# A change to a kernel

A Trainium2 kernel in raw Bass. Each change is traced through the code before it is run; then its result is given, and at the end why.

## The inputs

From the reference program:

~~~python
D_MODEL = 1024
BATCH = 1
SEQ = 256
DEPTH = 2
DEC_BATCH = 1
DEC_SEQ = 256
PAST_LEN = 128
GRID_W = 64
Q_BLOCK = 128
ROPE_THETA = 10000.0
EPS = 1e-6
N_HEADS_A = 8
N_KV_HEADS_A = 2
HEAD_DIM_A = 64
N_HEADS_B = 8
QK_NOPE_DIM = 64
QK_ROPE_DIM = 32
V_DIM_B = 64
Q_LORA = 256
KV_LORA = 128
WIDTH_A = N_HEADS_A * HEAD_DIM_A
WIDTH_B = N_HEADS_B * V_DIM_B
D_MIX = WIDTH_A + WIDTH_B
KV_WIDTH_A = N_KV_HEADS_A * HEAD_DIM_A
D_IN = WIDTH_A + 2 * KV_WIDTH_A + Q_LORA + KV_LORA + QK_ROPE_DIM
D_FF = 2816
CONV_W = 3
N_MOD = 6
kernel_name = "hybrid_gqa_mla_convffn_encoder"
_drawn_inputs = setup_inputs
def setup_inputs(seed: int = 0) -> dict:
    key = jax.random.key(seed)
    ks = jax.random.split(key, 24)
    f32 = jnp.float32
    def nrm(k, shape, scale):
        return jax.random.normal(k, shape, f32) * scale
    def gain(k, shape):
        return 1.0 + 0.02 * jax.random.normal(k, shape, f32)
    return {
        "x_prompt": nrm(ks[0], (BATCH, SEQ, D_MODEL), 1.0),
        "x_sample": nrm(ks[1], (DEC_BATCH, DEC_SEQ, D_MODEL), 1.0),
        "c_prompt": nrm(ks[2], (BATCH, D_MODEL), 1.0),
        "c_sample": nrm(ks[3], (DEC_BATCH, D_MODEL), 1.0),
        "w_ada": nrm(ks[4], (DEPTH, D_MODEL, N_MOD * D_MODEL), 0.02),
        "b_ada": nrm(ks[5], (DEPTH, N_MOD * D_MODEL), 0.01),
        "g_attn": gain(ks[6], (DEPTH, D_MODEL)),
        "w_in": nrm(ks[7], (DEPTH, D_MODEL, D_IN), D_MODEL ** -0.5),
        "g_q_a": gain(ks[8], (DEPTH, HEAD_DIM_A)),
        "g_k_a": gain(ks[9], (DEPTH, HEAD_DIM_A)),
        "g_cq": gain(ks[10], (DEPTH, Q_LORA)),
        "w_uq": nrm(ks[11], (DEPTH, Q_LORA, N_HEADS_B * (QK_NOPE_DIM + QK_ROPE_DIM)), Q_LORA ** -0.5),
        "g_ckv": gain(ks[12], (DEPTH, KV_LORA)),
        "w_ukv": nrm(ks[13], (DEPTH, KV_LORA, N_HEADS_B * (QK_NOPE_DIM + V_DIM_B)), KV_LORA ** -0.5),
        "g_out_a": gain(ks[14], (DEPTH, WIDTH_A)),
        "g_out_b": gain(ks[15], (DEPTH, WIDTH_B)),
        "w_o": nrm(ks[16], (DEPTH, D_MIX, D_MODEL), D_MIX ** -0.5),
        "g_ffn": gain(ks[17], (DEPTH, D_MODEL)),
        "w_up": nrm(ks[18], (DEPTH, D_MODEL, 2 * D_FF), D_MODEL ** -0.5),
        "conv_w": nrm(ks[19], (DEPTH, CONV_W, 2 * D_FF), CONV_W ** -0.5),
        "conv_b": nrm(ks[20], (DEPTH, 2 * D_FF), 0.01),
        "w_down": nrm(ks[21], (DEPTH, D_FF, D_MODEL), D_FF ** -0.5),
        "g_final": gain(ks[22], (D_MODEL,)),
    }
def setup_inputs(seed=0):
    import zlib
    import numpy as np
    out = dict(_drawn_inputs(seed))
    spreads = {}
    factors = {'g_attn': 8.0,
     'g_q_a': 8.0,
     'g_k_a': 8.0,
     'g_cq': 8.0,
     'g_ckv': 6.842,
     'g_out_a': 7.082,
     'g_out_b': 7.209,
     'g_ffn': 5.532,
     'conv_b': 8.0,
     'g_final': 2.821}
    for name, (base, spread) in spreads.items():
        noise = np.random.default_rng([zlib.crc32(name.encode()), seed]).standard_normal(out[name].shape)
        drawn = base * np.exp(spread * noise) if base else spread * noise
        out[name] = __import__('jax').numpy.asarray(drawn.astype(out[name].dtype))
    for name, factor in factors.items():
        out[name] = (out[name] * factor).astype(out[name].dtype)
    return out
~~~

## The kernel

This version passes the check below. Parts that the changes do not touch are left out, as marked.

~~~python
from contextlib import ExitStack
import concourse.bass as bass
import numpy as np
from concourse import mybir
F32 = mybir.dt.float32
F32R = mybir.dt.float32r
ALU = mybir.AluOpType
ACT = mybir.ActivationFunctionType
AX_X = mybir.AxisListType.X
P = 128
D_MODEL = 1024
DEPTH = 2
SEQ = 256
NSEQ = 2
T = NSEQ * SEQ
TT = T // P
KD = D_MODEL // P
# ... lines 18 to 21 left out
HD = 64
# ... lines 23 to 25 left out
QK_B = NOPE + ROT
Q_LORA = 256
KV_LORA = 128
D_FF = 2816
FT = D_FF // P
N_MOD = 6
# ... lines 32 to 39 left out
SLOT = 1024
RING = 4
# ... lines 42 to 53 left out
SLOTS = _at
ROUNDS = SLOTS // RING
# ... lines 56 to 59 left out
PC_GCQ = PC_GOUT + KD
PC_GCKV = PC_GCQ + 2
PC_BADA = PC_GCKV + 1
PC_CW = PC_BADA + N_MOD * KD
PC_CB = PC_CW + 3 * 2 * FT
NPC = PC_CB + 2 * FT
SHIFT_A, SCALE_A, GATE_A, SHIFT_F, SCALE_F, GATE_F = range(N_MOD)
UNITS = [("a", s, p + 4 * g, g == 0) for s in range(NSEQ) for p in range(4) for g in range(2)]
# ... lines 68 to 87 stand in the diff
NORM_A_AT = 24
# ... lines 89 to 96 stand in the diff
    take("rstd1", 6)
    for c in range(len(CHUNKS)):
        for t in range(TT):
            take(("proj", c, t), t)
    for j in range(3):
        take(("lat", j), 4 + j)
    for s in range(4):
        for t in range(TT):
            take(("uq", s, t), t)
# ... lines 106 to 112 stand in the diff
        if i + 1 < NU and UNITS[i + 1][3]:
            take(("qt", i + 1), 4 + pairs % 2)
            pairs += 1
        if 0 <= i < NU:
            take(("s", i), i % 3)
        if 0 <= i - LAG_P < NU:
            take(("pt", i - LAG_P), 3)
        if 0 <= i - LAG_O < NU:
# ... lines 121 to 151 stand in the diff
        def sem(name):
            return ctx.enter_context(nc.semaphore(name))
        def put(name, shape, dt=F32, at=None):
            size = 4 * int(np.prod(shape[1:]))
            if at is None:
                at = base[0]
                base[0] += (size + 31) // 32 * 32
            return nc.alloc_sbuf_tensor_at(name, shape, dt, offset=at)
# ... lines 160 to 163 left out
        at_act = base[0]
        a_hi = put("a_hi", [P, 8, T], F32R)
        a_lo = put("a_lo", [P, 8, T], F32R)
        w_raw = put("w_raw", [P, RING, SLOT])
# ... lines 168 to 174 stand in the diff
        o_sb = put("o_sb", [P, TT, D_MODEL])
        rstd_diag = put("rstd_diag", [P, TT, P])
# ... lines 177 to 183 stand in the diff
        gfin = put("gfin", [P, KD])
        tab = put("tab", [P, 2, 2 * (HD + ROT)])
        ident = put("ident", [P, P])
        ones = put("ones", [P, P])
# ... lines 188 to 194 stand in the diff
        st_qk = put("st_qk", [P, 2, 40])
        st_o = put("st_o", [P, 2, 8])
# ... lines 197 to 206 left out
        ct_hi = put("ct_hi", [P, 3, T], F32R, at=at_act)
        ct_lo = put("ct_lo", [P, 3, T], F32R, at=at_act + 6144)
        prob = put("prob", [P, 3, 2, SEQ], at=at_act + 2048)
        prob_t = put("prob_t", [P, 2, 2, SEQ], at=at_act + 16384)
# ... lines 211 to 218 stand in the diff
        sq_qk = put("sq_qk", [P, TT, 4 * HD], at=at_o)
        rope_tmp = put("rope_tmp", [P, TT, 4 * HD], at=at_o + 4096)
        junk = put("junk", [P, 512], at=at_o + 14336)
        u_sb = put("u_sb", [P, 2, 2, T], at=at_proj)
        sil = put("sil", [P, 2, T], at=at_proj + 8192)
        af = put("af", [P, 2, T], at=at_proj + 12288)
        ps = ctx.enter_context(nc.psum_tensor("ps", [P, 8, 512], F32))
# ... lines 226 to 231 left out
        c_landed = sem("c_landed")
        shift0_landed = [sem(f"shift0_landed{k}") for k in range(2)]
        row_ready = sem("row_ready")
        loaded = sem("loaded")
        raw_landed = [sem(f"raw_landed{j}") for j in range(RING)]
        raw_free = sem("raw_free")
        hi_done = sem("hi_done")
        split_done = sem("split_done")
# ... lines 240 to 248 stand in the diff
        ssum_ready = sem("ssum_ready")
        diag_ready = sem("diag_ready")
# ... lines 251 to 286 left out
        def n_use(L, key):
            return USE[L][key][1]
        def wait_full(eng, L, key, plus=0):
            eng.wait_ge(full[bank(key)], n_use(L, key) + 1 + plus)
        def wait_free(eng, L, key, plus=0):
            n = n_use(L, key) + plus
            if type(n) is not int or n > 0:
                eng.wait_ge(free[bank(key)], n)
        def rot_view(ap, f):
# ... lines 296 to 301 stand in the diff
                sp.wait_ge(ada_used, 8 * n_vec + kt + 1)
                sp.dma_start(ada_raw[:, kt % 4, :], ada_slots[8 * n_vec + kt]).then_inc(ada_landed[kt % 4], 16)
            def load_round(L, r):
                for j in range(RING):
# ... lines 306 to 316 stand in the diff
                sp.dma_start(x[:, 4 * half:4 * half + 4, :], x_t[:, 4 * half:4 * half + 4, :]).then_inc(loaded, 16)
            sp.dma_start(par[:], params).then_inc(loaded, 16)
            sp.dma_start(gqk[:], g_qk).then_inc(loaded, 16)
            sp.dma_start(gfin[:], g_fin).then_inc(loaded, 16)
            sp.dma_start(tab[:], tables).then_inc(loaded, 16)
            sp.dma_start(ident[:], ident_d).then_inc(loaded, 16)
# ... lines 323 to 329 left out
            for k in range(KD):
                sp.wait_ge(y_done, k + 1)
                sp.dma_start(y_t[:, k, :], x[:, k, :]).then_inc(stored, 16)
            sp.wait_ge(stored, 16 * KD)
        @block.gpsimd
        def _(pool):
# ... lines 336 to 351 left out
            for L in range(DEPTH):
# ... lines 353 to 357 left out
                pool.wait_ge(free[bank(wait_b)], n_use(L, wait_b) + 1)
# ... lines 359 to 364 left out
                for t in range(TT):
                    nc.gpsimd.tensor_tensor(qb[:, t, :, NOPE:], qb[:, t, :, NOPE:],
                                            cos_b[:, t % 2:t % 2 + 1, :].broadcast_to([P, HEADS, ROT]), ALU.mult)
                    nc.gpsimd.tensor_copy(kb[:, t, :, NOPE:], kr_rot[:, t:t + 1, :].broadcast_to([P, HEADS, ROT]))
                nc.gpsimd.drain()
# ... lines 370 to 386 stand in the diff
        def _(pe):
            mm = nc.tensor.matmul
            pe.sem_inc(slot_free, RING - 1)
            def slot(L, s):
                pe.wait_ge(split_done, L * SLOTS + s + 1)
                return s % RING
            def product(out, stat, mov, first, last, release=0):
                hh = mm(out, stat[0], mov[0], start=first, stop=False)
                hl = mm(out, stat[0], mov[1], start=False, stop=False)
                if release >= 1:
                    hh.then_inc(slot_free, 1)
# ... lines 398 to 417 stand in the diff
            def norm_sums(L, half):
                n = 2 * L + half
                last_norm = L == DEPTH
                next_key = None if last_norm else [("proj", 0, 0), ("up", 0, 0, 0)][half]
                used = USES[6] if last_norm else n_use(L, f"norm{half + 1}")
                pe.wait_ge(ssum_ready, n + 1)
                if used > 0:
                    pe.wait_ge(free[6], used)
                for t in range(TT):
                    last = mm(ps[:, 6, t:t + 1], ssum[:, t * P:t * P + P], ones[:, 0:1], start=True, stop=True)
                last.then_inc(full[6], 1)
# ... lines 429 to 431 left out
                pe.wait_ge(free[6], used + 1)
# ... lines 433 to 435 left out
                last.then_inc(full[6], 1)
# ... lines 437 to 454 left out
            def down_tile(L, g, m, ks, release):
                key = ("down", g, m)
                n = GROUPS[g]
                j = slot(L, S_DOWN[g] + m)
                if 0 in ks:
                    wait_free(pe, L, key)
                for k in ks:
                    if m == 0:
                        pe.wait_ge(a_ready, L * FT + sum(GROUPS[:g]) + k + 1)
                    last = product(ps[:, bank(key), :], [r[:, j, k * P:k * P + P] for r in (w_hi, w_lo)],
                                   [r[:, k, :] for r in (a_hi, a_lo)], k == 0, k == n - 1, release * int(k == ks[0]))
                if n - 1 in ks:
                    last.then_inc(full[bank(key)], 1)
            pe.wait_ge(const_ready, 1)
            pe.wait_ge(c_ready, 1)
            for k in range(KD):
                if k % 4 == 0:
                    pe.wait_ge(shift0_landed[k // 4], 16)
                for b in range(2):
                    last = mm(ps[0:NSEQ, b, :], cact[:, k, :], shift0[:, k, b * 512:(b + 1) * 512], start=(k == 0),
                              stop=(k == KD - 1))
                    if k == KD - 1:
                        last.then_inc(full[b], 1)
            pe.wait_ge(loaded, 16 * N_LOADS)
            pe.wait_ge(row_ready, 1)
            for j in range(KD):
# ... lines 481 to 487 stand in the diff
                    if c == len(CHUNKS) - 1:
                        pe.wait_ge(lat_ready, L + 1)
                        for j in range(3):
# ... lines 491 to 493 left out
                            last.then_inc(full[4 + j], 1)
                    halves = [0, 0]
                    def part(k, t, first, last, release=0):
                        j = halves[k // 4]
                        w = [r[:, j, (k % 4) * width:(k % 4 + 1) * width] for r in (w_hi, w_lo)]
                        st = [r[:, k, t * P:t * P + P] for r in (h_hi, h_lo)]
# ... lines 500 to 511 left out
                    else:
                        for t in range(TT):
# ... lines 514 to 518 left out
                            last.then_inc(full[t], 1)
                width = 2 * QK_B
                for s in range(4):
# ... lines 522 to 524 left out
                    for t in range(TT):
# ... lines 526 to 530 left out
                        last.then_inc(full[t], 1)
                pe.wait_ge(ct_ready, 3 * L + 3)
                for s in range(2):
                    j = slot(L, S_UKV + s)
                    for t in range(TT):
# ... lines 536 to 542 stand in the diff
                    last = nc.tensor.transpose(ps[:, 7, t * P:t * P + P], proj[:, t, C_K:C_K + P], ident[:])
                last.then_inc(full[7], 1)
                for i in range(-1, NU + LAG_O):
                    if i + 1 < NU and UNITS[i + 1][3]:
                        group, s, h, _ = UNITS[i + 1]
# ... lines 548 to 559 left out
                        last.then_inc(full[b], 1)
# ... lines 561 to 563 left out
                    if 0 <= i < NU:
                        group, s, h, _ = UNITS[i]
# ... lines 566 to 570 left out
                        for q in range(2):
                            if group == "a":
                                o = 64 * (h // 4)
                                st, mv = qk_t[o:o + 64, buf, q * P:q * P + P], ka_t[o:o + 64, s * SEQ:(s + 1) * SEQ]
                            else:
                                st, mv = qk_t[0:QK_B, buf, q * P:q * P + P], qk_t[0:QK_B, buf, SEQ:2 * SEQ]
                            last = mm(ps[:, i % 3, q * SEQ:(q + 1) * SEQ], st, mv, start=True, stop=True)
                        last.then_inc(full[i % 3], 1)
                    if 0 <= i - LAG_P < NU:
# ... lines 580 to 587 left out
                        last.then_inc(full[3], 1)
                    if 0 <= i - LAG_O < NU:
                        u = i - LAG_O
                        group, s, h, _ = UNITS[u]
# ... lines 592 to 602 left out
                        last.then_inc(full[b], 1)
# ... lines 604 to 606 left out
                    output_transposes(L, k)
                for m in range(2):
# ... lines 609 to 620 stand in the diff
                    if g == 0:
                        peeled = 1
                        for k in range(KD):
                            pe.wait_ge(h_ready, 16 * L + 8 + k + 1)
                            for j in range(2):
                                key = ("up", 0, 0, j)
                                if k == 0:
                                    slot(L, S_UP[0] + j)
                                    wait_free(pe, L, key)
# ... lines 630 to 632 left out
                                if k == KD - 1:
                                    last.then_inc(full[bank(key)], 1)
                        for j in range(2, RING):
                            key = ("up", 0, 1, j - 2)
                            slot(L, S_UP[0] + j)
                            wait_free(pe, L, key)
# ... lines 639 to 641 left out
                            last.then_inc(full[bank(key)], 1)
                    with pe.Fori(peeled, n // 2) as it:
                        for e in range(2):
                            for half in range(2):
                                key = ("up", g, e, half)
                                pe.wait_ge(split_done, 4 * it + (L * SLOTS + S_UP[g] + 2 * e + half + 1))
                                wait_free(pe, L, key, it)
                                j = (S_UP[g] + 2 * e + half) % RING
                                for k in range(KD):
                                    last = product(ps[:, bank(key), :],
# ... lines 652 to 665 stand in the diff
        def _(act):
            A = nc.scalar.activation
# ... lines 668 to 672 left out
            def root_of_norm(n_full, n):
                act.wait_ge(full[6], n_full)
                A(root[:], ps[:, 6, 0:TT], ACT.Sqrt, bias=eps[:], scale=1.0 / D_MODEL)
                nc.scalar.drain()
                act.sem_inc(free[6], 1)
                act.sem_inc(root_ready, 1)
            def make_h(L, half):
                sh, sc = (SHIFT_A, SCALE_A) if half == 0 else (SHIFT_F, SCALE_F)
                act.wait_ge(mod_ready, max(ADA_NUMBER[(L, sc)], ADA_NUMBER.get((L, sh), 0)) + 2)
                for k in range(KD):
                    n = 16 * L + 8 * half + k
                    act.wait_ge(xn_ready, n + 1)
                    if n >= 2:
# ... lines 686 to 693 stand in the diff
                A(sq_x[:, n % 2, :], x[:, k, :], ACT.Square).then_inc(sq_ready, 1)
# ... lines 695 to 702 left out
            def stats(g, s):
                for t in (2 * s, 2 * s + 1):
                    A(junk_o[:], o_sb[:, t, 512 * g:512 * g + 512], ACT.Square, scale=512 ** -0.5,
                      accum_out=st_o[:, 0, 2 * t + g:2 * t + g + 1])
                    nc.scalar.drain()
            def group_root(g):
                A(st_o[:, 1, g::2], st_o[:, 0, g::2], ACT.Sqrt, bias=eps[:]).then_inc(o_root, 1)
            def output_hi(L, k):
# ... lines 711 to 718 stand in the diff
                if k >= 2:
                    act.wait_ge(sq_q, k - 1)
                square_x(k, k)
            for b in range(2):
                act.wait_ge(full[b], 1)
# ... lines 724 to 726 left out
            for b in range(2):
                act.sem_inc(free[b], 1)
            for s in range(3):
                split_hi(0, s)
            for L in range(DEPTH):
# ... lines 732 to 734 left out
                for c, (col, width) in enumerate(CHUNKS):
                    for t in range(TT):
                        wait_full(act, L, ("proj", c, t))
                        nc.scalar.copy(proj[:, t, col:col + width], ps[:, t, 0:width]).then_inc(free[t], 1)
                    if c == 1:
                        nc.scalar.drain()
                        for t in range(TT):
                            A(junk[:, 0:Q_LORA], proj[:, t, C_CQ:C_CQ + Q_LORA], ACT.Square, scale=Q_LORA ** -0.5,
                              accum_out=st_lat[:, 0, t:t + 1])
                            nc.scalar.drain()
                            A(junk[:, 0:KV_LORA], proj[:, t, C_CKV:C_CKV + KV_LORA], ACT.Square,
                              scale=KV_LORA ** -0.5, accum_out=st_lat[:, 0, 4 + t:5 + t])
                            nc.scalar.drain()
                        A(st_lat[:, 1, :], st_lat[:, 0, :], ACT.Sqrt, bias=eps[:]).then_inc(lat_sq, 1)
                    if c >= 2:
# ... lines 750 to 755 left out
                        A(qk_stat(1, h0, nh), qk_stat(0, h0, nh), ACT.Sqrt, bias=eps[:],
                          scale=1.0 / HD).then_inc(qk_root, 1)
                    if c == len(CHUNKS) - 2:
                        for j in range(3):
                            wait_full(act, L, ("lat", j))
                            A(ct_hi[:, j, :], ps[:, 4 + j, :], ACT.Identity,
                              scale=par[:, L, PC_GCQ + j:PC_GCQ + j + 1]).then_inc(ct_hi_ready, 1)
# ... lines 763 to 789 left out
                for i in range(-1, NU):
# ... lines 791 to 804 left out
                    if i >= 0:
# ... lines 806 to 809 left out
                        for q in range(2):
                            A(prob[:, i % 3, q, :], ps[:, i % 3, q * SEQ:(q + 1) * SEQ], ACT.Exp,
                              bias=nmx[:, i, q:q + 1], scale=d ** -0.5, accum_out=sme[:, i, q:q + 1])
# ... lines 813 to 815 left out
                        if i in STATS_AT_UNIT:
                            g, s = STATS_AT_UNIT[i]
                            key = ("o", 16 * g + 8 * s + 7)
# ... lines 819 to 842 left out
                for g, n in enumerate(GROUPS):
                    first = sum(GROUPS[:g])
                    with act.Fori(0, n // 2) as it:
                        for e in range(2):
                            tile = L * FT + first + e
                            for half in range(2):
                                ft = 2 * it + (half * FT + first + e)
                                key = ("up", g, e, half)
                                act.wait_ge(full[bank(key)], it + (n_use(L, key) + 1))
                                A(u_sb[:, e, half, :], ps[:, bank(key), :], ACT.Identity,
                                  bias=par[:, L, bass.ds(ft + PC_CB, 1)],
                                  scale=par[:, L, bass.ds(ft + (PC_CW + 2 * FT), 1)]).then_inc(mid_tap, 1)
                            act.wait_ge(taps_done, 2 * it + (tile + 1))
                            A(sil[:, e, :], u_sb[:, e, 1, :], ACT.Silu).then_inc(sil_ready, 1)
                            act.wait_ge(af_ready, 2 * it + (tile + 1))
                            nc.scalar.copy(a_hi[:, bass.ds(2 * it + e, 1), :], af[:, e:e + 1, :]).then_inc(a_hi_ready, 1)
# ... lines 859 to 876 left out
            root_of_norm(USES[6] + 1, 2 * DEPTH)
# ... lines 878 to 925 stand in the diff
                V.reciprocal(rstd[:], root[:])
                V.drain()
                for t in range(TT):
                    V.tensor_scalar(rstd_diag[:, t, :], ident[:], rstd[:, t:t + 1], None, ALU.mult)
                V.drain()
                dve.sem_inc(diag_ready, 1)
            def normalise(L, half):
                root_diagonals(2 * L + half)
                wait_full(dve, L, f"rstd{half + 1}")
# ... lines 935 to 939 left out
                for k in range(KD):
                    V.tensor_tensor(xn[:, k % 2, :], x[:, k, :], ps[:, 6, :], ALU.mult).then_inc(xn_ready, 1)
                    if k == KD - 1:
                        V.drain()
                        dve.sem_inc(free[6], 1)
# ... lines 945 to 956 left out
            def output_lo(L, k):
# ... lines 958 to 962 left out
                dve.sem_inc(free[k % 4], 1)
# ... lines 964 to 969 left out
            def update_x(L, key, k, v, plus=0, done=True):
                wait_full(dve, L, key, plus)
# ... lines 972 to 980 stand in the diff
                dve.sem_inc(free[bank(key)], 1)
# ... lines 982 to 999 stand in the diff
                    g = gqk[:, L, w:w + 1, :]
                    V.tensor_tensor(cg[:, w], cos_a, g.broadcast_to([P, 2, HD]), ALU.mult)
# ... lines 1002 to 1026 left out
                for n, (w, h0, nh) in enumerate(QK_BLOCKS, len(QK_BLOCKS) * L):
# ... lines 1028 to 1057 left out
                    if n % len(QK_BLOCKS) == 1:
                        for j in range(3):
                            dve.wait_ge(ct_hi_ready, 3 * L + j + 1)
                            V.scalar_tensor_tensor(out=ct_lo[:, j, :], in0=ps[:, 4 + j, :],
                                                   scalar=par[:, L, PC_GCQ + j:PC_GCQ + j + 1],
                                                   in1=ct_hi[:, j, :].bitcast(F32), op0=ALU.mult, op1=ALU.subtract)
                            V.drain()
                            dve.sem_inc(free[4 + j], 1)
# ... lines 1066 to 1073 stand in the diff
                        wait_full(dve, L, ("s", i))
                        V.tensor_reduce(out=mx[:, i, :], in_=ps[:, i % 3, :].rearrange("p (q k) -> p q k", q=2),
                                        op=ALU.max, axis=AX_X)
                        V.drain()
                        V.tensor_scalar(nmx[:, i, :], mx[:, i, :], -d ** -0.5, None, ALU.mult).then_inc(max_ready, 1)
                    if 0 <= i - LAG_P < NU:
# ... lines 1080 to 1086 left out
                        dve.sem_inc(free[3], 1)
                        dve.sem_inc(pt_ready, 1)
                    if 0 <= i - LAG_O < NU:
                        u = i - LAG_O
                        group, s, h, _ = UNITS[u]
# ... lines 1092 to 1094 left out
                        V.tensor_tensor(o_sb[:, 2 * s:2 * s + 2, col:col + HD],
                                        ps[:, b, 0:2 * HD].rearrange("p (q d) -> p q d", q=2),
                                        rin[:, u, :].rearrange("p (q o) -> p q o", o=1).broadcast_to([P, 2, HD]),
                                        ALU.mult).then_inc(free[b], 1)
# ... lines 1099 to 1102 left out
                for k in range(LAG_O - 1, KD // 2 - 1):
                    output_lo(L, k)
# ... lines 1105 to 1111 stand in the diff
                for m in range(KD):
                    update_x(L, ("wo", m), m, GATE_A)
                    if m >= 1:
                        add_square(n_sq + m - 1)
# ... lines 1116 to 1122 stand in the diff
                    def tile(i, quad):
                        e = i % 2
                        at = 4 * quad + (first + i)
                        for half in range(2):
                            key = ("up", g, i, half)
                            b = bank(key)
                            dve.wait_ge(mid_tap, 8 * quad + (2 * (L * FT + first + i) + half + 1))
# ... lines 1130 to 1137 left out
                            dve.sem_inc(free[b], 1)
# ... lines 1139 to 1144 left out
                        lo_at = bass.ds(4 * quad + i, 1)
                        V.tensor_tensor(a_lo[:, lo_at, :], af[:, e:e + 1, :], a_hi[:, lo_at, :].bitcast(F32),
                                        ALU.subtract).then_inc(a_ready, 1)
# ... lines 1148 to 1154 stand in the diff
                    n_sq = 2 * KD + 2 * KD * L
                    for m in range(KD):
                        update_x(L, ("down", g, m), m, GATE_F, done=g == len(GROUPS) - 1)
# ... lines 1158 to 1164 stand in the diff
            dve.wait_ge(full[6], USES[6] + 2)
# ... lines 1166 to 1172 stand in the diff
def QT_BUF(u):
    return _block_of(u) % 2
# ... lines 1175 to 1194 left out
def _pack(inp):
    f = {k: np.asarray(v) for k, v in inp.items()}
    xs = np.concatenate([f["x_prompt"].reshape(SEQ, D_MODEL), f["x_sample"].reshape(SEQ, D_MODEL)], 0)
# ... lines 1198 to 1206 stand in the diff
    order = []
    base_cq = wa + 2 * kva
    order += list(range(base_cq, base_cq + Q_LORA + KV_LORA + ROT))
# ... lines 1210 to 1226 left out
    up = by_column_tile(f["w_up"], KD)
# ... lines 1228 to 1235 left out
    par = [_columns(f["g_attn"], KD), _columns(f["g_ffn"], KD),
           _columns(f["g_out_a"], KD // 2), _columns(f["g_out_b"], KD // 2),
           _columns(f["g_cq"], 2), _columns(f["g_ckv"], 1), _columns(f["b_ada"], N_MOD * KD),
# ... lines 1239 to 1245 stand in the diff
    return {k: np.ascontiguousarray(v) for k, v in ins.items()}
def kernel(**inputs):
# ... lines 1248 to 1252 left out
    y = nc.dram_tensor("y_t", (P, KD, T), F32, kind="ExternalOutput").ap()
# ... lines 1254 to 1257 left out
~~~

## The check

Each version is built for the chip and then run in the instruction-level simulator with its race detector on. The run must end, and the outputs must be finite and agree with the reference within bounds. A version can fail by a data race, a semaphore race, a deadlock, NaN or inf, wrong values, a read of memory that it has not written, or a refusal by the build. The simulator fills memory that was never written with NaN and refuses most reads of bytes that still belong to an earlier tile.

## Change 1, to the kernel above

~~~diff
--- before.py
+++ after.py
@@ -68,20 +68,17 @@
 UNITS += [("b", s, h, True) for s in range(NSEQ) for h in range(HEADS)]
 NU = len(UNITS)
 QK_BLOCKS = [(0, 0, 4), (0, 4, 4), (1, 8, 2)]
-STAGES = ["in", "attn", "wo", "up0", "down0", "up1", "down1", "up2"]
-def stage_vectors(L):
-    out = {"attn": (L, SCALE_F), "up0": (L, GATE_F)}
-    if L == 0:
-        out.update({"in": (L, GATE_A), "attn": (L, SHIFT_F), "wo": (L, SCALE_F)})
-    if L + 1 < DEPTH:
-        out.update({"down0": (L + 1, SHIFT_A), "up1": (L + 1, SCALE_A), "down1": (L + 1, GATE_A), "up2": (L + 1, SHIFT_F)})
-    return out
-ORDER = [(0, SCALE_A)] + [stage_vectors(L)[st] for L in range(DEPTH) for st in STAGES if st in stage_vectors(L)]
+ADA_FIRST = (0, SCALE_A)
+ADA_STAGES = {0: {"in": [(0, GATE_A)], "attn": [(0, SHIFT_F)], "wo": [(0, SCALE_F)], "up0": [(0, GATE_F)],
+                  "down0": [(1, SHIFT_A)], "up1": [(1, SCALE_A)], "down1": [(1, GATE_A)], "up2": [(1, SHIFT_F)],
+                  "down2": [(1, SCALE_F)]},
+              1: {"up0": [(1, GATE_F)]}}
+ORDER = [ADA_FIRST] + [v for L in range(DEPTH) for vs in ADA_STAGES[L].values() for v in vs]
 ADA_NUMBER = {v: n for n, v in enumerate(ORDER)}
-ADA_AT_UP = [{0: (0, 1), 1: (2, 3), 2: (4,), 3: (5,), 4: (6,), 5: (7,)}] * 2 + [{0: (0, 1), 1: (2, 3), 2: (4, 5), 3: (6, 7)}]
-ADA_AT_DOWN = [(), (0, 1), (2, 3), (4,), (5, 6), (7,), (), ()]
+ADA_AT_UP = [{i: (i,) for i in range(8)}, {i: (i,) for i in range(8)},
+             {0: (0, 1), 1: (2, 3), 2: (4,), 3: (5,), 4: (6,), 5: (7,)}]
+ADA_AT_DOWN = [(0, 1), (2,), (3,), (4,), (5,), (6,), (7,), ()]
 LAG_P, LAG_O = 2, 3
-ADA_VECTOR_E = 3
 NORM_WARM = (8, 14)
 WARM_UP = {-1: 14, 0: 12, 1: 8, 2: 6}
 STATS_AT_UNIT = {12: (0, 0), 20: (0, 1), 28: (1, 0)}
@@ -89,8 +86,6 @@
 def plan_banks(L, count):
     use = {}
     def take(key, bank):
-        if key[0] == "mod" and key[1] not in stage_vectors(L):
-            return
         use[key] = (bank, count[bank])
         count[bank] += 1
     take("norm1", 6)
@@ -106,7 +101,6 @@
     for s in range(2):
         for t in range(TT):
             take(("ukv", s, t), t)
-    take(("mod", "in"), 7)
     take("kat", 7)
     pairs = 0
     for i in range(-1, NU + LAG_O):
@@ -121,31 +115,25 @@
             take(("o", i - LAG_O), 6 + (i - LAG_O) % 2)
     for k in range(KD):
         take(("ot", k), k % 4)
-    take(("mod", "attn"), 7)
     for m in range(KD):
         take(("wo", m), 4 + m % 2)
-    take(("mod", "wo"), 7)
     take("norm2", 6)
     take("rstd2", 6)
     for g, n in enumerate(GROUPS):
         for i in range(n):
             take(("up", g, i, 0), 2 * (i % 2))
             take(("up", g, i, 1), 2 * (i % 2) + 1)
-        take(("mod", f"up{g}"), 7)
         for m in range(KD):
             take(("down", g, m), 4 + m % 2)
-        take(("mod", f"down{g}"), 7)
     return use
-USES = [1, 1, 0, 0, 0, 0, 0, 2]
+USES = [1, 1, 0, 0, 0, 0, 0, 1]
 USE = [plan_banks(L, USES) for L in range(DEPTH)]
 def ada_rounds(L):
-    out = {3: 4, 4: 4, 7: 4, 8: 4}
     if L == 0:
-        out.update({1: 4, 2: 4, 5: 4, 6: 4})
-    if L + 1 < DEPTH:
-        out.update({10: 4, 11: 4, 13: 4, 14: 2, 15: 2, 16: 4, 17: 4, 19: 4, 20: 4})
-    return out
-def encoder_kernel(nc, x_t, c_t, w_slots, ada_slots, params, g_qk, g_fin, tables, ident_d, y_t):
+        return {1: 4, 2: 4, 3: 4, 4: 4, 5: 4, 6: 4, 7: 3, 8: 3, 9: 2, 10: 4, 11: 4, 12: 2, 13: 2, 14: 2, 15: 2,
+                16: 4, 17: 4, 18: 2, 19: 3, 20: 3, 21: 4, 22: 4}
+    return {7: 3, 8: 3, 9: 2}
+def encoder_kernel(nc, x_t, c_t, c_rows, w_slots, shift_slots, ada_slots, params, g_qk, g_fin, tables, ident_d, y_t):
     ctx = ExitStack()
     with ctx:
         base = [16512]
@@ -168,7 +156,8 @@
         w_hi = put("w_hi", [P, RING, SLOT], F32R)
         w_lo = put("w_lo", [P, RING, SLOT], F32R)
         ada_raw = put("ada_raw", [P, 4, SLOT])
-        ada_acc = put("ada_acc", [P, NSEQ, SLOT])
+        c_all = put("c_all", [P, NSEQ, SLOT])
+        ada_prod = put("ada_prod", [P, SLOT])
         at_proj = base[0]
         proj = put("proj", [P, TT, D_IN])
         at_o = base[0]
@@ -177,7 +166,7 @@
         rstd = put("rstd", [P, TT])
         root = put("root", [P, TT])
         ssum = put("ssum", [P, T])
-        mod = put("mod", [P, N_MOD, KD, NSEQ])
+        mod = put("mod", [P, DEPTH, N_MOD, KD, NSEQ])
         cact = put("cact", [P, KD, NSEQ])
         par = put("par", [P, DEPTH, NPC])
         gqk = put("gqk", [P, DEPTH, 2, HD])
@@ -188,7 +177,6 @@
         eps = put("eps", [P, 1])
         kr_tmp = put("kr_tmp", [P, TT, ROT])
         kr_rot = put("kr_rot", [P, TT, ROT])
-        shift_row = put("shift_row", [NSEQ, SLOT])
         cg = put("cg", [P, 2, 2, HD])
         sg_t = put("sg_t", [P, 2, 2, HD])
         st_lat = put("st_lat", [P, 2, 8])
@@ -211,8 +199,8 @@
         qk_t = put("qk_t", [P, 2, T], at=at_act + 20480)
         ka_t = put("ka_t", [P, T], at=at_act + 24576)
         qb_tmp = put("qb_tmp", [P, TT, HEADS, ROT], at=at_act + 26624)
-        ada_part = put("ada_part", [P, SLOT], at=at_act + 26624)
         junk_o = put("junk_o", [P, 512], at=at_act)
+        shift_row = put("shift_row", [NSEQ, SLOT], at=at_o)
         xn = put("xn", [P, 2, T], at=at_o)
         hf = put("hf", [P, 2, T], at=at_o + 4096)
         sq_x = put("sq_x", [P, 2, T], at=at_o + 10240)
@@ -240,9 +228,9 @@
         slot_free = sem("slot_free")
         ada_landed = [sem(f"ada_landed{j}") for j in range(4)]
         ada_used = sem("ada_used")
-        acc_ready = sem("acc_ready")
         mod_ready = sem("mod_ready")
         c_ready = sem("c_ready")
+        c_rows_ready = sem("c_rows_ready")
         full = [sem(f"bank_full{b}") for b in range(8)]
         free = [sem(f"bank_free{b}") for b in range(8)]
         const_ready = sem("const_ready")
@@ -296,6 +284,7 @@
             return ap.rearrange("p t (s f d) -> p t s f d", s=2, f=2)[:, :, :, f, :]
         block = ctx.enter_context(nc.Block())
         N_LOADS = 7
+        assert sum(ada_rounds(L).get(r, 0) for L in range(DEPTH) for r in range(ROUNDS)) == KD * (len(ORDER) - 1)
         @block.sync
         def _(sp):
             def load_ada(n_vec, kt):
@@ -306,11 +295,12 @@
                     sp.wait_ge(raw_free, L * SLOTS + RING * r + j + 1)
                     sp.dma_start(w_raw[:, j, :], w_slots[L * SLOTS + RING * r + j]).then_inc(raw_landed[j], 16)
             sp.dma_start(cact[:], c_t).then_inc(c_landed, 16)
+            sp.dma_start(c_all[:], c_rows).then_inc(c_landed, 16)
             for half in range(2):
                 for kt in range(2):
                     load_ada(0, 4 * half + kt)
                 sp.dma_start(shift0[:, 4 * half:4 * half + 4, :],
-                             ada_slots[SHIFT0 + 4 * half:SHIFT0 + 4 * half + 4].rearrange("k p n -> p k n")
+                             shift_slots[4 * half:4 * half + 4].rearrange("k p n -> p k n")
                              ).then_inc(shift0_landed[half], 16)
                 for kt in range(2, 4):
                     load_ada(0, 4 * half + kt)
@@ -370,17 +360,6 @@
                 nc.gpsimd.tensor_tensor(qb[:, :, :, NOPE:], qb[:, :, :, NOPE:], qb_tmp[:], ALU.add)
                 nc.gpsimd.drain()
                 pool.sem_inc(b_ready, 1)
-                n = ADA_NUMBER[stage_vectors(L)["attn"]]
-                pool.wait_ge(ada_used, 4 + KD * n + ADA_VECTOR_E)
-                for kt in range(ADA_VECTOR_E, KD):
-                    pool.wait_ge(ada_landed[kt % 4], 16 * (2 * n + kt // 4 + 1))
-                    for s in range(NSEQ):
-                        nc.gpsimd.tensor_scalar(ada_part[:], ada_raw[:, kt % 4, :], cact[:, kt, s:s + 1], None, ALU.mult)
-                        nc.gpsimd.drain()
-                        nc.gpsimd.tensor_tensor(ada_acc[:, s, :], ada_acc[:, s, :], ada_part[:], ALU.add)
-                        nc.gpsimd.drain()
-                    pool.sem_inc(ada_used, 1)
-                pool.sem_inc(acc_ready, 1)
                 lo_slot((S_WO + 3) % RING, L * SLOTS + S_WO + 3)
                 lo_rounds(L, S_WO // RING + 1, ROUNDS)
         @block.tensor
@@ -398,20 +377,6 @@
                 if release >= 2:
                     hl.then_inc(slot_free, 1)
                 return mm(out, stat[1], mov[0], start=False, stop=last)
-            def sum_mod(L, stage):
-                if L is not None and stage not in stage_vectors(L):
-                    return
-                if L is None:
-                    pe.wait_ge(acc_ready, 1)
-                    pe.wait_ge(free[7], 1)
-                else:
-                    pe.wait_ge(acc_ready, ADA_NUMBER[stage_vectors(L)[stage]] + 1)
-                    wait_free(pe, L, ("mod", stage))
-                for j in range(KD):
-                    for s in range(NSEQ):
-                        last = mm(ps[:, 7, 2 * j + s:2 * j + s + 1], ada_acc[:, s, P * j:P * j + P], ones[:, 0:1],
-                                  start=True, stop=True)
-                last.then_inc(full[7], 1)
             def keep_warm(b, count):
                 for _ in range(count):
                     mm(ps[:, b, 0:P], ones[:], ones[:], start=True, stop=True)
@@ -481,7 +446,6 @@
                 last = nc.tensor.transpose(ps[:, 7, 2 * j:2 * j + 2], shift_row[:, j * P:(j + 1) * P],
                                            ident[0:NSEQ, 0:NSEQ])
             last.then_inc(full[7], 1)
-            sum_mod(None, None)
             for L in range(DEPTH):
                 norm_sums(L, 0)
                 for c, (col, width) in enumerate(CHUNKS):
@@ -536,7 +500,6 @@
                         wait_free(pe, L, ("ukv", s, t))
                         product(ps[:, t, :], [r[:, 2, t * P:t * P + P] for r in (ct_hi, ct_lo)],
                                 [r[:, j, 0:512] for r in (w_hi, w_lo)], True, True, int(t == 0)).then_inc(full[t], 1)
-                sum_mod(L, "in")
                 wait_free(pe, L, "kat")
                 pe.wait_ge(qk_ready, len(QK_BLOCKS) * (L + 1))
                 for t in range(TT):
@@ -609,12 +572,10 @@
                     out_tile(L, m, range(KD // 2), int(m == 0))
                 for k in range(KD // 2, KD):
                     output_transposes(L, k)
-                sum_mod(L, "attn")
                 for m in range(2):
                     out_tile(L, m, range(KD // 2, KD), int(m == 1))
                 for m in range(2, KD):
                     out_tile(L, m, range(KD), 1)
-                sum_mod(L, "wo")
                 norm_sums(L, 1)
                 for g, n in enumerate(GROUPS):
                     peeled = 0
@@ -652,14 +613,11 @@
                                                    [r[:, j, k * P:k * P + P] for r in (w_hi, w_lo)],
                                                    [r[:, k, :] for r in (h_hi, h_lo)], k == 0, k == KD - 1, int(k == 0))
                                 last.then_inc(full[bank(key)], 1)
-                    sum_mod(L, f"up{g}")
                     for m in range(2):
                         down_tile(L, g, m, range(n - 1), int(m == 0))
                     for m in range(2):
                         down_tile(L, g, m, range(n - 1, n), int(m == 1))
                     for m in range(2, KD):
-                        if m == KD - 1:
-                            sum_mod(L, f"down{g}")
                         down_tile(L, g, m, range(n), 1)
             norm_sums(DEPTH, 0)
         @block.scalar
@@ -686,8 +644,8 @@
                         act.wait_ge(h_ready, n - 1)
                     for s in range(NSEQ):
                         c = slice(s * SEQ, (s + 1) * SEQ)
-                        A(hf[:, k % 2, c], xn[:, k % 2, c], ACT.Identity, bias=mod[:, sh, k, s:s + 1],
-                          scale=mod[:, sc, k, s:s + 1])
+                        A(hf[:, k % 2, c], xn[:, k % 2, c], ACT.Identity, bias=mod[:, L, sh, k, s:s + 1],
+                          scale=mod[:, L, sc, k, s:s + 1])
                     nc.scalar.drain()
                     nc.scalar.copy(h_hi[:, k, :], hf[:, k % 2, :]).then_inc(h_hi_ready, 1)
             def square_x(k, n):
@@ -711,8 +669,9 @@
                 wait_full(act, L, ("ot", k))
                 A(h_hi[:, k, :], ps[:, k % 4, :], ACT.Identity,
                   scale=par[:, L, PC_GOUT + k:PC_GOUT + k + 1]).then_inc(ot_hi_ready, 1)
-            act.wait_ge(c_landed, 16)
+            act.wait_ge(c_landed, 32)
             A(cact[:], cact[:], ACT.Silu).then_inc(c_ready, 1)
+            A(c_all[:], c_all[:], ACT.Silu).then_inc(c_rows_ready, 1)
             act.wait_ge(loaded, 16 * N_LOADS)
             act.wait_ge(const_ready, 1)
             for k in range(KD):
@@ -878,48 +837,34 @@
         @block.vector
         def _(dve):
             V = nc.vector
-            def ada_number(L, stage):
-                return ADA_NUMBER[stage_vectors(L)[stage]]
-            def ada_slots_of(L, stage, kts):
-                if stage not in stage_vectors(L):
-                    return
-                n = ada_number(L, stage)
-                for kt in kts:
-                    if kt == 0:
-                        ada_start(n)
-                    ada_slot(n, kt)
-            def ada_start(n):
-                if n >= 1:
-                    dve.wait_ge(mod_ready, n + 1)
-                V.memset(ada_acc[:], 0.0)
-                V.drain()
-            def ada_slot(n, kt):
-                dve.wait_ge(ada_landed[kt % 4], 16 * (2 * n + kt // 4 + 1))
+            def ada_slots_of(L, stage, js):
+                for v in ADA_STAGES[L].get(stage, ()):
+                    for j in js:
+                        ada_slot(ADA_NUMBER[v], j)
+            def ada_slot(n, j):
+                dve.wait_ge(ada_landed[j % 4], 16 * (2 * n + j // 4 + 1))
+                L, v = ORDER[n]
                 for s in range(NSEQ):
-                    V.scalar_tensor_tensor(out=ada_acc[:, s, :], in0=ada_raw[:, kt % 4, :], scalar=cact[:, kt, s:s + 1],
-                                           in1=ada_acc[:, s, :], op0=ALU.mult, op1=ALU.add)
-                V.drain()
+                    V.scalar_tensor_tensor(out=ada_prod[:], in0=ada_raw[:, j % 4, :], scalar=1.0, in1=c_all[:, s, :],
+                                           op0=ALU.mult, op1=ALU.mult, accum_out=mod[:, L, v, j, s:s + 1])
+                    V.drain()
                 dve.sem_inc(ada_used, 1)
-                if kt == KD - 1:
-                    dve.sem_inc(acc_ready, 1)
-            def ada_finish(L, stage):
-                if stage in stage_vectors(L):
-                    dve.wait_ge(full[7], n_use(L, ("mod", stage)) + 1)
-                    finish(*stage_vectors(L)[stage])
-            def finish(L, v):
+                if j == KD - 1:
+                    if n == 0:
+                        dve.wait_ge(loaded, 16 * N_LOADS)
+                    finish(L, v, mod[:, L, v, :, :])
+            def finish(L, v, total):
+                m = mod[:, L, v, :, :]
                 bias = par[:, L, PC_BADA + v * KD:PC_BADA + (v + 1) * KD]
-                V.tensor_tensor(mod[:, v, :, :], ps[:, 7, 0:2 * KD].rearrange("p (k s) -> p k s", s=2),
-                                bias.rearrange("p (k o) -> p k o", o=1).broadcast_to([P, KD, NSEQ]), ALU.add)
+                V.tensor_tensor(m, total, bias.rearrange("p (k o) -> p k o", o=1).broadcast_to([P, KD, NSEQ]), ALU.add)
                 V.drain()
                 if v in (SCALE_A, SCALE_F):
                     g0 = PC_GATTN if v == SCALE_A else PC_GFFN
-                    V.tensor_scalar(mod[:, v, :, :], mod[:, v, :, :], 1.0, None, ALU.add)
+                    V.tensor_scalar(m, m, 1.0, None, ALU.add)
                     V.drain()
-                    V.tensor_tensor(mod[:, v, :, :], mod[:, v, :, :],
-                                    par[:, L, g0:g0 + KD].rearrange("p (k o) -> p k o", o=1).broadcast_to([P, KD, NSEQ]),
-                                    ALU.mult)
+                    V.tensor_tensor(m, m, par[:, L, g0:g0 + KD].rearrange("p (k o) -> p k o", o=1).broadcast_to(
+                        [P, KD, NSEQ]), ALU.mult)
                     V.drain()
-                dve.sem_inc(free[7], 1)
                 dve.sem_inc(mod_ready, 1)
             def root_diagonals(n):
                 dve.wait_ge(root_ready, n + 1)
@@ -972,9 +917,9 @@
                 for s in range(NSEQ):
                     c = slice(s * SEQ, (s + 1) * SEQ)
                     if type(k) is int:
-                        xs, gate = x[:, k, c], mod[:, v, k, s:s + 1]
+                        xs, gate = x[:, k, c], mod[:, L, v, k, s:s + 1]
                     else:
-                        xs, gate = x[:, bass.ds(k, 1), c], mod[:, v, bass.ds(k, 1), s]
+                        xs, gate = x[:, bass.ds(k, 1), c], mod[:, L, v, bass.ds(k, 1), s]
                     V.scalar_tensor_tensor(out=xs, in0=ps[:, bank(key), c], scalar=gate, in1=xs,
                                            op0=ALU.mult, op1=ALU.add)
                 V.drain()
@@ -982,18 +927,17 @@
                 if done:
                     dve.sem_inc(x_upd, 1)
             dve.sem_inc(ada_used, 4)
-            dve.wait_ge(c_ready, 1)
+            dve.wait_ge(c_rows_ready, 1)
             V.memset(ssum[:], 0.0)
-            ada_start(0)
-            for kt in range(KD):
-                ada_slot(0, kt)
+            for j in range(KD):
+                ada_slot(0, j)
             dve.wait_ge(const_ready, 1)
             for k in range(KD):
                 add_square(k)
             dve.sem_inc(ssum_ready, 1)
-            for n, v in enumerate((SHIFT_A, SCALE_A)):
-                dve.wait_ge(full[7], n + 1)
-                finish(0, v)
+            dve.wait_ge(full[7], 1)
+            finish(0, SHIFT_A, ps[:, 7, 0:2 * KD].rearrange("p (k s) -> p k s", s=2))
+            dve.sem_inc(free[7], 1)
             for L in range(DEPTH):
                 normalise(L, 0)
                 for w in range(2):
@@ -1066,8 +1010,7 @@
                             dve.sem_inc(ct_ready, 1)
                         ada_slots_of(L, "in", range(3, 4))
                 ada_slots_of(L, "in", range(4, 8))
-                ada_finish(L, "in")
-                ada_slots_of(L, "attn", range(0, ADA_VECTOR_E))
+                ada_slots_of(L, "attn", range(0, 8))
                 for i in range(NU + LAG_O):
                     if i < NU:
                         d = HD if UNITS[i][0] == "a" else QK_B
@@ -1105,7 +1048,6 @@
                 normalise_group(L, 1)
                 for k in range(KD // 2 - 1, KD):
                     output_lo(L, k)
-                ada_finish(L, "attn")
                 V.memset(ssum[:], 0.0)
                 V.drain()
                 n_sq = KD + 2 * KD * L
@@ -1116,7 +1058,6 @@
                     ada_slots_of(L, "wo", [m])
                 add_square(n_sq + KD - 1)
                 dve.sem_inc(ssum_ready, 1)
-                ada_finish(L, "wo")
                 normalise(L, 1)
                 for g, n in enumerate(GROUPS):
                     first = sum(GROUPS[:g])
@@ -1148,7 +1089,6 @@
                     for i in range(n):
                         tile(i % 4, i // 4)
                         ada_slots_of(L, f"up{g}", ADA_AT_UP[g].get(i, ()))
-                    ada_finish(L, f"up{g}")
                     if g == len(GROUPS) - 1:
                         V.memset(ssum[:], 0.0)
                         V.drain()
@@ -1158,7 +1098,6 @@
                         if g == len(GROUPS) - 1 and m >= 1:
                             add_square(n_sq + m - 1)
                         ada_slots_of(L, f"down{g}", ADA_AT_DOWN[m])
-                    ada_finish(L, f"down{g}")
                 add_square(n_sq + KD - 1)
                 dve.sem_inc(ssum_ready, 1)
             root_diagonals(2 * DEPTH)
@@ -1166,7 +1105,6 @@
             for k in range(KD):
                 V.scalar_tensor_tensor(out=x[:, k, :], in0=x[:, k, :], scalar=gfin[:, k:k + 1], in1=ps[:, 6, :],
                                        op0=ALU.mult, op1=ALU.mult).then_inc(y_done, 1)
-SHIFT0 = (DEPTH * N_MOD - 1) * KD
 _BLOCKS = [u for u in range(NU) if UNITS[u][3]]
 def _block_of(u):
     return max(n for n, first in enumerate(_BLOCKS) if first <= u)
@@ -1198,9 +1136,10 @@
     x_t = xs.T.reshape(KD, P, T).transpose(1, 0, 2)
     cs = np.concatenate([f["c_prompt"], f["c_sample"]], 0)
     c_t = cs.reshape(NSEQ, KD, P).transpose(2, 1, 0)
-    ada = f["w_ada"].reshape(DEPTH, KD, P, N_MOD, SLOT).transpose(0, 3, 1, 2, 4).reshape(DEPTH * N_MOD * KD, P, SLOT)
-    order = ORDER + [(0, SHIFT_A)]
-    ada = ada.reshape(DEPTH, N_MOD, KD, P, SLOT)[[L for L, _ in order], [v for _, v in order]].reshape(-1, P, SLOT)
+    c_rows = np.broadcast_to(cs.reshape(1, NSEQ, D_MODEL), (P, NSEQ, D_MODEL))
+    shift = f["w_ada"][0].reshape(KD, P, N_MOD, SLOT)[:, :, SHIFT_A]
+    ada = f["w_ada"].reshape(DEPTH, D_MODEL, N_MOD, KD, P).transpose(0, 2, 3, 4, 1)
+    ada = ada[[L for L, _ in ORDER], [v for _, v in ORDER]].reshape(-1, P, SLOT)
     slots = np.zeros((DEPTH, SLOTS, P, SLOT), np.float32)
     w_in = f["w_in"]
     wa, kva = HEADS * HD, KV_HEADS * HD
@@ -1239,7 +1178,8 @@
            _columns(f["conv_w"], 2 * FT).reshape(P, DEPTH, 6 * FT), _columns(f["conv_b"], 2 * FT)]
     gqk = np.stack([f["g_q_a"], f["g_k_a"]], 1)
     ins = {
-        "x_t": x_t, "c_t": c_t, "w_slots": slots.reshape(DEPTH * SLOTS, P, SLOT), "ada_slots": ada,
+        "x_t": x_t, "c_t": c_t, "c_rows": c_rows, "w_slots": slots.reshape(DEPTH * SLOTS, P, SLOT),
+        "shift_slots": shift, "ada_slots": ada,
         "params": np.concatenate(par, -1), "g_qk": np.broadcast_to(gqk, (P, *gqk.shape)),
         "g_fin": _columns(f["g_final"], KD), "tables": _tables(), "ident": np.eye(P, dtype=np.float32),
     }
~~~

### Trace

1. The diff, hunk by hunk.
 - Tables: `ADA_STAGES`, `ORDER`, `ADA_AT_UP`, `ADA_AT_DOWN`; `ADA_VECTOR_E` goes.
 - `plan_banks`: all `("mod", ...)` takes of bank 7 go; `USES[7]` goes from 2 to 1. `ada_rounds` gets new counts; `encoder_kernel` gains `c_rows` and `shift_slots`.
 - SBUF: `ada_acc` (8192 bytes) is replaced by `c_all` (8192) and `ada_prod` (4096); `mod` gains a DEPTH axis; `shift_row` moves to `at_o`; `ada_part` goes.
 - Semaphores: `acc_ready` goes, `c_rows_ready` comes.
 - SP: loads `c_all`, and takes shift0 from `shift_slots`; a build assert is added.
 - Pool: its share of the attn vector goes. PE: `sum_mod` and its calls go.
 - ACT: `mod[:, L, ...]`, `c_landed` 32, Silu of `c_all`.
 - DVE: `ada_slot` becomes a product with `accum_out` into `mod`; `finish` takes its source as an argument; the calls move.
 - `_pack`: transposed ada slots, `c_rows`, `shift`.

2. Vector list. `ORDER` is (0,SCALE_A), (0,GATE_A), (0,SHIFT_F), (0,SCALE_F), (0,GATE_F), (1,SHIFT_A), (1,SCALE_A), (1,GATE_A), (1,SHIFT_F), (1,SCALE_F), (1,GATE_F): 11 entries. With (0,SHIFT_A) from the PE path, all 12 are covered. The assert needs 8*10 = 80. Layer 0 gives 24 (rounds 1-6), 8 (7-9), 8 (10,11), 8 (12-15), 8 (16,17), 8 (18-20), 8 (21,22) = 72; layer 1 gives 8. The sum is 80 if round 22 exists. `CHUNKS` and `GROUPS` are left out; five chunks of two slots, 4 uq, 2 ukv, 8 wo, 44 up and 24 down give 92 slots = 23 rounds. That closes it under this reading.

3. Layout. `reshape(DEPTH, D_MODEL, N_MOD, KD, P).transpose(0, 2, 3, 4, 1)` is (L, v, j, p, d), so slot 8n+j has row p = output column 128j+p and free index d. `c_all[p, s, d]` is silu(c[s, d]) on every partition. The sum over d lands in `mod[:, L, v, j, s:s+1]`, which is the [p, k, s] layout of the old matmul result. `shift` is (KD, P, SLOT), as `"k p n -> p k n"` needs.

4. Is the DVE instruction legal? Its two SBUF inputs `ada_raw[:, j % 4, :]` and `c_all[:, s, :]` are [P, 1024] and start at partition 0, so the quadrant hazard in the Trainium skill's VectorE page does not arise. The scalar is the immediate 1.0. Output `ada_prod` is [P, 1024], the accumulator output [P, 1]. The Trainium skill does not say which reduction `accum_out` applies for this instruction; a sum is the plain reading. `V.drain()` stands between the two s trips, so the overwrite of `ada_prod` and the later read in `finish` are ordered.

5. Start-up. `act.wait_ge(c_landed, 32)` needs both DMAs in full, so no partial count can satisfy it. `c_rows_ready` is raised by the Silu on `c_all`; DVE waits for it before slot 0. SP's `load_ada(0, 4)` waits `ada_used` >= 5 = 4 + slot 0 done, and DVE reaches that without anything later from SP. At j = 7 with n = 0, DVE waits for `loaded`; could SP be behind DVE there? All eight slots are issued once slots 0-3 are consumed, so SP goes on to `par`. No cycle.

6. `mod_ready`. Increments: n=0 gives 1, SHIFT_A gives 2, then vector n gives n+2. `make_h(0,0)` waits max(0, 0)+2 = 2, so it needs both. `make_h(0,1)` waits max(3,2)+2 = 5; (0,SCALE_F) finishes at wo m=7, the fifth. `make_h(1,0)` waits 8 and `make_h(1,1)` waits 11, reached in down2 of layer 0. The gates are read on DVE after `finish`: (0,GATE_A) in "in", (0,GATE_F) at up0 tile 7, (1,GATE_A) in down1, (1,GATE_F) in layer 1's up0. Each has its drain. ACT reads and DVE writes concern different (L, v) bytes.

7. Bank 7. The transposes give `full[7]` 1; DVE waits 1, finishes SHIFT_A and raises `free[7]` to 1 after the drains. `USES[7]` = 1 makes kat wait for `free[7]` >= 1 and its reader for `full[7]` >= 2. Every later bank 7 count comes from the same `plan_banks`, and each removed take had exactly one removed full and one removed free. Layer 1 matches too.

8. `shift_row` on `at_o`: bytes 0-4095. `sq_x` is at 10240-14335, `hf` at 4096, `junk` at 14336, so only `xn` overlaps. Can DVE write `xn` before PE has read the row? `normalise(0, 0)` follows `dve.wait_ge(full[7], 1)`, attached to the last transpose, and the Trainium skill's TensorE page says matmuls complete in program order. ACT's writes come before via `row_ready`. Closed.

9. Ada buffer reuse. Global slot Q waits `ada_used` >= Q+1, that is Q-3 slots done, so slot Q-4 is consumed. DVE waits 16*(2n + j//4 + 1): for n=1, j=5 that is 64, the fourth load into buffer 1. The increment follows `V.drain()`.

10. Does SP deadlock on `ada_used`? Let q count slots after vector 0; q needs q-3 done.
 - Round 4: q 12-15 need 9-12 done, attn 0-3, whose data came in round 3. DVE now does attn 4-7 before attention, needing weight slots 16-19 loaded first, so raw 12-15 (uq, ukv) split. Those are needed by products that precede attention, and DVE owes them `ct_ready`, given earlier.
 - Round 6: q 20-23 need wo 0-3, weight slots 16-19.
 - Round 8: q 29 needs 26 done, up0 tile 1, slots up to 27. Round 9: q 31 needs up0 tile 3, slots up to 31.

11. The reverse side: DVE waiting for a load behind weights. Up0 tile 6 wants q30 in round 9, behind loads 36-39, which need raw 32-35 split; tile 6 has used 36, 37, so that is done. Tile 3 wants q27, behind 32-35, needing raw 28-31: used. Down0 m=0 wants q32, 33 (round 10), behind raw 36-39: used; m=3 wants q36 (round 11), behind raw 40-43: used. Up2 tile 1 wants q58, 59 (round 19), behind raw 72-75: used. Tile 3 wants q61 (round 20), behind raw 76-79: used. Down2 m=3 wants q68 (round 22), behind raw 84-87: used. Layer 1 rounds 7-9 repeat up0. No cycle.

12. Consumption. `ADA_AT_DOWN` covers 0-7 by m=6; up tables 0 and 1 need eight tiles and table 2 six. That fits groups 8, 8, 6 for 22 tiles with eight `a_hi` rows; `GROUPS` itself is not printed.

13. Space. +4096 (`ada_prod`) +384 (`mod`) -4096 (`shift_row`) = +384 bytes. Growth is small and the full total cannot be formed, since lines are left out.

14. Removed waits. Pool's `ada_used` increments for attn 3-7 are replaced by DVE's eight per vector, so the total is kept. No printed line still uses `acc_ready`, `ada_acc`, `SHIFT0` or `stage_vectors`.

15. Weighing. No fault is found. The riskiest new access is DVE's `xn` over `shift_row`, closed by `dve.wait_ge(full[7], 1)`; the riskiest schedule point is attn 4-7 before attention, closed in step 10. What remains is the accumulator's reduction and the left-out group and space lines. The forecast is a pass.

Verdict before the run: it passes the check (chance of passing: 85 in 100).

### Result

The version passed the check.

## Why change 1 passed

A near version failed with a data race:

~~~text
RaceCondition: Single-core race (core 0)
WRITE(ada_prod_59) without proper synchronization with prior op WRITE(ada_prod_59) which is DVE instruction #2, but this WRITE is only synchronized with DVE instructions through #0.
[cut]
~~~

From that version to this one:

~~~diff
--- before.py
+++ after.py
@@ -848,5 +848,5 @@
                     V.scalar_tensor_tensor(out=ada_prod[:], in0=ada_raw[:, j % 4, :], scalar=1.0, in1=c_all[:, s, :],
                                            op0=ALU.mult, op1=ALU.mult, accum_out=mod[:, L, v, j, s:s + 1])
-                V.drain()
+                    V.drain()
                 dve.sem_inc(ada_used, 1)
                 if j == KD - 1:
~~~

Each `ada_slot` call issues two `V.scalar_tensor_tensor` instructions, for s = 0 and s = 1. Both write the full products to the single scratch tile `ada_prod[:]`, while the sums go to separate columns through `accum_out=mod[:, L, v, j, s:s + 1]`. The place most easily broken is therefore a write after write on one engine. The `V.drain()` inside the s loop orders the first write before the second. It also orders the last write of one slot before the first of the next, and the sums before `finish` reads them.

The near version had one drain after the loop. Its message names a WRITE of `ada_prod_59` against a prior WRITE, DVE instruction #2, with synchronization only through #0. The two are likely the s = 0 and s = 1 writes of one slot, since that pair is all that lost a drain. The rule comes from the message: on DVE, an earlier write by the same engine still needs something that orders it.

No printed line reads `ada_prod`, so on a chip that overlap would probably leave the sums intact (not run). The other change of risk, bank 7, holds because `USES` ends in 1, matching the single `dve.sem_inc(free[7], 1)` after `finish(0, SHIFT_A, ...)`.

The trace in hindsight. The forecast was right. Step 4 decided it: it placed `V.drain()` between the two s trips and named the overwrite of `ada_prod`, although step 15 ranked other places as riskier. Step 8 is false in "so only `xn` overlaps": `sq_qk`, at `at_o` with 4 * 256 * 4 = 4096 bytes, and `o_sb`, which begins at `at_o`, cover `shift_row` too. The order it gives for `xn` stands. Steps 2, 10, 11 and 12 rested on the left-out `CHUNKS` and `GROUPS` or on slot numbers assumed from them, and step 13 left the space total open. The pass settles for the simulator and the build that the counts, the space and the reduction by `accum_out` serve.

To carry over. When a reduction moves into `accum_out` and the elementwise result goes to one shared scratch tile, check that an explicit drain, or a wait that covers the earlier write, stands between every two writes of that tile, inside the innermost loop, even if nothing reads it.
